# A change to a kernel

A Trainium2 kernel in Tile. Each change is traced through the code before it is run; then its result is given, and at the end why.

## The inputs

From the reference program:

~~~python
D_MODEL = 1024
BATCH = 1
SEQ = 1024
DEPTH = 2
DEC_BATCH = 8
DEC_SEQ = 1
PAST_LEN = 4096
PAGE_SIZE = 128
N_A_LAYERS = DEPTH // 2
N_B_LAYERS = DEPTH - N_A_LAYERS
EXPAND = 2
D_INNER = EXPAND * D_MODEL
A_HEAD = 64
A_HEADS = D_INNER // A_HEAD
DECAY_LORA = 64
ICLR_LORA = 64
VRES_LORA = 32
GN_EPS = A_HEAD * 1e-5
B_HEADS = 16
QK_NOPE = 128
QK_ROPE = 64
V_HEAD = D_INNER // B_HEADS
KV_LORA = 256
Q_LORA = 384
ROPE_THETA = 10000.0
Q_BLOCK = 128
NORM_EPS = 1e-6
ATTN_SCALE = (QK_NOPE + QK_ROPE) ** -0.5
kernel_name = 'yoco_rwkv7_mla_decoder_step'
F32 = jnp.float32
~~~

The reference program's inputs, by name, type and shape:

~~~text
x_prompt: float32 [1, 1024, 1024]
x_sample: float32 [8, 1, 1024]
state_wkv: float32 [1, 8, 32, 64, 64]
state_shift: float32 [1, 8, 1024]
cache_ckv: float32 [320, 128, 256]
cache_kpe: float32 [320, 128, 64]
page_table: int32 [8, 32]
a_norm_w: float32 [1, 1024]
a_mix: float32 [1, 6, 1024]
a_w_in: float32 [1, 4, 1024, 2048]
a_w0: float32 [1, 2048]
a_w1: float32 [1, 1024, 64]
a_w2: float32 [1, 64, 2048]
a_a0: float32 [1, 2048]
a_a1: float32 [1, 1024, 64]
a_a2: float32 [1, 64, 2048]
a_v0: float32 [0, 2048]
a_v1: float32 [0, 1024, 32]
a_v2: float32 [0, 32, 2048]
a_k_k: float32 [1, 2048]
a_k_a: float32 [1, 2048]
a_r_k: float32 [1, 32, 64]
a_lnx_w: float32 [1, 2048]
a_lnx_b: float32 [1, 2048]
a_w_out: float32 [1, 2048, 1024]
kv_in_norm_w: float32 [1024]
w_dkv: float32 [1024, 320]
kv_norm_w: float32 [256]
w_uk: float32 [256, 16, 128]
w_uv: float32 [256, 16, 128]
b_norm_w: float32 [1, 1024]
b_w_in: float32 [1, 1024, 2432]
b_q_norm_w: float32 [1, 384]
b_w_uq: float32 [1, 384, 3072]
b_w_out: float32 [1, 2048, 1024]
final_norm_w: float32 [1024]
~~~

## The kernel

This version passes the check below. Parts that the changes do not touch are left out, as marked.

~~~python
import math
from contextlib import ExitStack
import numpy as np
import concourse.bass as bass
import concourse.tile as tile
from concourse import mybir
from concourse.bass import ds, ts
from concourse._compat import with_exitstack
F32 = mybir.dt.float32
F32R = mybir.dt.float32r
BF16 = mybir.dt.bfloat16
I32 = mybir.dt.int32
AF = mybir.ActivationFunctionType
ALU = mybir.AluOpType
AX = mybir.AxisListType
PSUM = bass.MemoryType.PSUM
DRAM = bass.MemoryType.DRAM
P = 128
D = 1024
S = 1024
NB = 8
T = S + NB
DI = 2048
KT = D // P
KI = DI // P
H = 32
C = 32
NC = S // C
NQ = 344
# ... lines 30 to 47 left out
def tile_yoco(ctx, tc, A, O, dbg=None):
    nc = tc.nc
    V, G, ACT, PE, SY = nc.vector, nc.gpsimd, nc.scalar, nc.tensor, nc.sync
    def mm(out, lhsT, rhs, start, stop):
        PE.matmul(out, lhsT=lhsT, rhs=rhs, start=start, stop=stop)
    def mm3(out, lh, ll, rh, rl, first, last):
        mm(out, lh, rh, first, False)
        mm(out, lh, rl, False, False)
        mm(out, ll, rh, False, last)
    def hi(out, in_, eng=None):
        if eng is None:
            ACT.copy(out, in_)
        else:
            eng.tensor_copy(out, in_)
    def lo(out, in_, hi_, eng=None):
        (eng or V).tensor_tensor(out, in_, hi_.bitcast(F32), ALU.subtract)
# ... lines 64 to 66 left out
    xT_d = scr("xT_d", (KT, P, T))
    hT_d = scr("hT_d", (KT, P, T))
    rT_d = scr("rT_d", (KI, P, T))
    zT_d = scr("zT_d", (KI, P, T))
    ra_d = scr("ra_d", (KI, P, NC, 64))
    xz_d = scr("xz_d", (2, NC, 64, KI, P))
    v_d = scr("v_d", (2, S, 16, 64))
    vs_d = scr("vs_d", (NB, DI))
    oz_d = scr("oz_d", (KI, P, T))
    n_d = scr("n_d", (KI, 2, NC, C, C))
    u_d = scr("u_d", (8, P, C, C))
# ... lines 78 to 83 left out
    ident = ctab[:, C_ID:C_ID + 128]
# ... lines 85 to 103 left out
    cstA = ca.enter_context(tc.tile_pool(name="cstA", bufs=1))
    gC = cstA.tile([P, KI, NC], F32, name="gC")
    bon = cstA.tile([P, 8, H], F32, name="bon")
    osT = cstA.tile([P, KI, NB], F32, name="osT")
    rkb = cstA.tile([P, KI, 2], F32, name="rkb")
    SM = cstA.tile([P, 5, KI, NB], F32, name="SM")
    dxs = cstA.tile([P, KT, NB], F32, name="dxs")
    with tc.tile_pool(name="vl", bufs=1) as vl, tc.tile_pool(name="vp", bufs=1, space=PSUM) as vp:
# ... lines 112 to 133 left out
        pb = vp.tile([P, nB], F32, name="pb")
        PE.transpose(pb, rb, ident[:nB, :nB])
        V.tensor_copy(vecB, pb)
    def vA(name, t):
        i = v16.index(name) * 16 + t
        return vecA[:, i:i + 1]
    def vB(name, t):
        i = voff[name] + t
        return vecB[:, i:i + 1]
# ... lines 143 to 156 left out
    def merge(*gs):
        live = [[0.0, 1.0 / n, g] for g, n in gs]
        while live:
            x = min(live, key=lambda q: q[0])
            try:
                next(x[2])
                x[0] += x[1]
            except StopIteration:
                live.remove(x)
    def run(g):
        for _ in g:
            pass
    w_in = A["a_w_in"][0]
    def wcols(i, c0, n):
        return w_in[i][:, c0:c0 + n].rearrange("(k p) c -> p k c", p=P)
    def wsplit(pool, src, nk, n, nm, tag="w", bufs=2, rb=1, eng=None):
        raw = pool.tile([P, nk, n], F32, tag=tag + "r", name=nm + "r", bufs=rb)
        SY.dma_start(raw, src)
        a = pool.tile([P, nk, n], F32R, tag=tag + "h", name=nm + "h", bufs=bufs)
        b = pool.tile([P, nk, n], F32R, tag=tag + "l", name=nm + "l", bufs=bufs)
        hi(a, raw)
        lo(b, raw, a, eng or G)
        return a, b
    def phase_a():
        with ExitStack() as px:
            ps = px.enter_context(tc.tile_pool(name="psa", bufs=8, space=PSUM))
            def psum(name, tag="ps", bufs=None):
                return ps.tile([P, 512], F32, tag=tag, name=name, bufs=bufs)
            hx = px.enter_context(ExitStack())
            hp = hx.enter_context(tc.tile_pool(name="hp", bufs=1, side="right"))
# ... lines 187 to 189 left out
            lp = ax.enter_context(tc.tile_pool(name="lora", bufs=1))
            th = [lp.tile([P, T], F32R, name=f"th{i}") for i in range(2)]
            with tc.tile_pool(name="xin", bufs=1) as xp:
# ... lines 193 to 247 left out
            mp = ax.enter_context(tc.tile_pool(name="mixed", bufs=1))
            mh = [mp.tile([P, T], F32R, name=f"mh{k}") for k in range(KT)]
            ml = [mp.tile([P, T], F32R, name=f"ml{k}") for k in range(KT)]
            def make_mixed(mixt, i, again=False):
                for k in range(KT):
                    if again:
                        h_ = mixt.tile([P, T], F32, tag="h2", name=f"h2_{k}")
                        ACT.dma_start(h_, hT_d[k])
                        d_ = mixt.tile([P, T], F32, tag="d2", name=f"d2_{k}")
                        G.tensor_tensor(d_[:, 1:S], h_[:, 0:S - 1], h_[:, 1:S], ALU.subtract)
                        V.tensor_scalar(d_[:, 0:1], h_[:, 0:1], -1.0, None, ALU.mult)
                        V.tensor_copy(d_[:, S:T], dxs[:, k, :])
                    else:
                        h_, d_ = hT[k], dxT[k]
                    mf = mixt.tile([P, T], F32, tag="mf", name=f"mf{i}_{k}")
                    V.scalar_tensor_tensor(mf, d_, vB("a_mix", 8 * i + k), h_, ALU.mult, ALU.add)
                    hi(mh[k], mf)
                    lo(ml[k], mf, mh[k])
            nsl = [slice(n * NQ, (n + 1) * NQ) for n in range(3)]
            def proj(wh, wlo, cols, nm, kt_outer=False):
                out = [[psum(f"{nm}_{c}_{n}") for n in range(3)] for c in cols]
                items = [(i, n) for i in range(len(cols)) for n in range(3)]
                order = ([(k, i, n) for k in range(KT) for i, n in items] if kt_outer
                         else [(k, i, n) for i, n in items for k in range(KT)])
                for k, i, n in order:
                    c0 = cols[i]
                    mm3(out[i][n][:, :NQ], wh[:, k, c0:c0 + P], wlo[:, k, c0:c0 + P], mh[k][:, nsl[n]],
                        ml[k][:, nsl[n]], k == 0, k == KT - 1)
                return out
            with tc.tile_pool(name="w1p", bufs=1) as wp:
                w1 = wp.tile([P, KT, P], F32, name="w1")
# ... lines 279 to 283 left out
                        V.tensor_scalar(wm[:, k, ts(li, 64)], w1[:, k, ts(li, 64)], vB("a_mix", 8 * (4 + li) + k),
                                        None, ALU.mult)
# ... lines 286 to 292 left out
                acc = [psum(f"l{n}") for n in range(3)]
# ... lines 294 to 308 left out
            with tc.tile_pool(name="w2p", bufs=1) as wp, tc.tile_pool(name="mx2", bufs=2) as mixt:
                nxt = wsplit(wp, wcols(0, 0, 256), KT, 256, "wr0")
                make_mixed(mixt, 0)
                for cb in range(8):
                    wh, wlo = nxt
                    if cb < 7:
                        nxt = wsplit(wp, wcols(0, 256 * cb + 256, 256), KT, 256, f"wr{cb + 1}")
                    else:
                        nxt = wsplit(wp, wcols(2, 0, 256), KT, 256, "wv0")
                    ko = cb in (0, 7)
                    for j in range(1 if ko else 2):
                        for i, p3 in enumerate(proj(wh, wlo, [0, P] if ko else [j * P], f"r{cb}_{j}", ko)):
                            row = mixt.tile([P, T], F32, tag="mf", name=f"rr{cb}{i}{j}")
# ... lines 322 to 325 left out
                for cb in range(8):
                    wh, wlo = nxt
                    if cb < 7:
                        nxt = wsplit(wp, wcols(2, 256 * cb + 256, 256), KT, 256, f"wv{cb + 1}")
                    ko = cb in (0, 7)
# ... lines 331 to 341 left out
                    for tt, n in tts:
                        o_ = pv[tt // 2][:n, ts(tt % 2, 256)]
                        sl = slice(tt * P, tt * P + n)
                        vt = mixt.tile([P, 2, 2, 64], F32, tag="vt", name=f"vt{cb}_{tt}", bufs=4)
                        if tt < 8:
                            src = o_.rearrange("p (q s d) -> p s q d", q=2, s=2)
                            (V.tensor_copy if tt % 2 else ACT.copy)(vt[:n], src)
                            SY.dma_start(v_d[:, sl, 2 * cb:2 * cb + 2, :].rearrange("s t q d -> t s (q d)"),
                                         vt.rearrange("p s q d -> p s (q d)"))
                        else:
                            V.tensor_copy(vt[:n].rearrange("p s q d -> p (s q d)"), o_)
# ... lines 353 to 364 stand in the diff
                fl = lambda t_: t_.rearrange("p c t -> p (c t)")
                def kload(ct):
                    d = st[ct] = {}
                    d["w"] = wsplit(wp, wcols(1, P * ct, P), KT, P, f"wk{ct}")
                    raw = wp.tile([P, P], F32, tag="l2r", name=f"l2r{ct}", bufs=2)
                    SY.dma_start(raw[0:64], A["a_w2"][0][:, ts(ct, P)])
                    SY.dma_start(raw[64:128], A["a_a2"][0][:, ts(ct, P)])
                    s2 = [wp.tile([P, P], F32R, tag=f"l2h{i}", name=f"l2h{i}_{ct}", bufs=2) for i in range(2)]
                    l2 = wp.tile([P, P], F32R, tag="l2l", name=f"l2l{ct}", bufs=2)
# ... lines 374 to 379 left out
                    R = d["R"] = kp.tile([P, T], F32, tag="R", name=f"R{ct}")
                    SY.dma_start(R, rT_d[ct])
                def ua(ct):
                    d = st[ct]
                    d["TW"] = kp.tile([P, T], F32, tag="TW", name=f"TW{ct}")
                    d["TA"] = kp.tile([P, T], F32, tag="TA", name=f"TA{ct}", bufs=2)
                    for i, dst in enumerate((d["TW"], d["TA"])):
                        me = slice(64 * i, 64 * i + 64)
                        for n in range(3):
                            p_ = psum(f"u{i}_{ct}_{n}")
# ... lines 390 to 403 stand in the diff
                    for n in range(3):
# ... lines 405 to 445 stand in the diff
                    XS = kp.tile([P, NC, P], F32, tag="XS", name=f"XS{ct}")
                    nts = kp.tile([P, NC, C], F32, tag="nts", name=f"nts{ct}")
                    for g in range(4):
                        p_ = psum(f"sc{ct}_{g}")
                        p3 = p_.rearrange("p (q t) -> p q t", t=64)
                        for q in range(8):
                            c = 8 * g + q
                            mm(p3[64:128, q, :], BK[0:64, c, :], RA[0:64, c, :], True, True)
                            mm(p3[0:64, q, :], BK[64:128, c, :], RA[64:128, c, :], True, True)
                        cs = slice(8 * g, 8 * g + 8)
# ... lines 456 to 461 stand in the diff
                            PE.transpose(p_[:, ts(m, P)], BK[:, 8 * g + 2 * m:8 * g + 2 * m + 2, :], ident)
                        v4 = p_.rearrange("p (m s d) -> p m s d", m=4, s=2)
                        x4 = XS[:, 8 * g:8 * g + 8, 0:64].rearrange("p (m u) d -> p m u d", u=2)
                        for u in range(2):
# ... lines 466 to 540 stand in the diff
        V.tensor_reduce(m, y, AX.X, ALU.add)
        V.tensor_scalar(m, m, 1.0 / 64, None, ALU.mult)
        yield
        G.tensor_tensor(y, y, bc(m), ALU.subtract)
        yield
        yield
        ACT.activation(sq, y, AF.Square)
        yield
        V.tensor_reduce(rs, sq, AX.X, ALU.add)
        V.tensor_scalar(rs, rs, 1.0 / 64, GN_EPS, ALU.mult, ALU.add)
        yield
        ACT.activation(rs, rs, AF.Sqrt)
        yield
        V.reciprocal(rs, rs)
        V.tensor_tensor(y, y, bc(rs), ALU.mult)
        yield
    def sample_step(sp, psum):
        vs = sp.tile([P, 5, 2, 64], F32, name="vs")
# ... lines 559 to 562 left out
        vv = sp.tile([P, 2, 64], F32, name="vv")
        lw = sp.tile([P, P], F32, name="lw")
        rk = sp.tile([P, 2, 64], F32, name="rk")
        for q in range(16):
            rows = slice(8 * q, 8 * q + 8)
            SY.dma_start(vv[rows].rearrange("p a b -> p (a b)"), vs_d[:, ts(q, P)])
            ACT.dma_start(lw[rows], A["a_lnx_w"][0:1, ts(q, P)].to_broadcast([NB, P]))
            SY.dma_start(rk[rows].rearrange("p a b -> p (a b)"),
                         A["a_r_k"][:, 2 * q:2 * q + 2, :].rearrange("o h d -> o (h d)").to_broadcast([NB, P]))
        yield
# ... lines 573 to 589 stand in the diff
                G.tensor_tensor(st, st, bv(W_), ALU.mult)
# ... lines 591 to 597 stand in the diff
                G.tensor_tensor(tmp, bk(sa), bv(B_), ALU.mult)
                yield
# ... lines 600 to 610 stand in the diff
        t2 = sp.tile([P, 2, 64], F32, name="t2s")
        yield from group_norm(y, m, rs, t2, P)
        V.tensor_tensor(y, y, lw.rearrange("p (a b) -> p a b", a=2), ALU.mult)
        V.tensor_tensor(t2, vs[:, R_], vs[:, K_], ALU.mult)
        V.tensor_tensor(t2, t2, rk, ALU.mult)
        V.tensor_reduce(m, t2, AX.X, ALU.add)
        V.tensor_tensor(t2, vv, m.unsqueeze(2).to_broadcast([P, 2, 64]), ALU.mult)
        V.tensor_tensor(y, y, t2, ALU.add)
# ... lines 619 to 630 stand in the diff
            lnw = xp.tile([P, DI], F32, name="lnw")
            ACT.dma_start(lnw, A["a_lnx_w"].to_broadcast([P, DI]))
            for s_ in range(2):
                rows = slice(64 * s_, 64 * s_ + 64)
                for i in range(NX):
                    (V if i % 2 else G).tensor_copy(
                        XZ[s_][i][rows, :, 0:64],
                        ident[rows, 64 * s_:64 * s_ + 64].unsqueeze(1).to_broadcast([64, 16, 64]))
                V.memset(ST[s_][0], 0.0)
                V.memset(ST[s_][1], 0.0)
            def psum(tag, name, bufs):
                return ps.tile([P, 512], F32, tag=tag, name=name, bufs=bufs)
            Us = {}
            def load(c):
# ... lines 645 to 653 left out
                src = u_d.rearrange("q (j c) a t -> c j a q t", j=4)[c]
# ... lines 655 to 661 left out
            def step(c):
                B, ci = divmod(c, 4)
# ... lines 664 to 668 left out
                if ci == 0:
                    ys[B] = w2.tile([P, 16, 2, 64], F32, tag="y", name=f"y{B}")
# ... lines 671 to 674 left out
                for g in range(2):
                    rh = w2.tile([P, 4, 64], F32, tag=f"rh{g}", name=f"rhs{c}_{g}")
                    for h in range(16 * g, 16 * g + 16):
                        j, q, s_ = h % 4, h // 4, h % 2
# ... lines 679 to 682 left out
                for g in range(2):
                    for h in range(16 * g, 16 * g + 16):
                        j, q = h % 4, h // 4
                        mm(pa[ts(j, 32), q, :], U[ts(j, 32), q, :], rhs[g][ts(j, 32), q - 4 * g, :], True, True)
                    for j in range(4):
                        sl = slice(4 * g, 4 * g + 4)
                        t_ = cur[0][64:96] if j % 2 == 0 else cur[1][0:32]
                        d = t_.rearrange("p (q two) d -> p q two d", two=2)[:, sl, j // 2, :]
                        (V.tensor_copy if j % 2 else ACT.copy)(d, pa[ts(j, 32), sl, :])
# ... lines 692 to 698 stand in the diff
                        rows = slice(64 * s_, 64 * s_ + 64)
                        qs = slice(8 * g, 8 * g + 8)
                        V.tensor_tensor(nx[s_][rows, qs, :], y3[0:64],
# ... lines 702 to 761 stand in the diff
                dst = O[2][0, 0].rearrange("(q two s) v k -> s two v q k", two=2, s=2)[s_]
                for t_ in range(2):
                    SY.dma_start(dst[t_], so[ts(t_, 64)])
    def rstd_row(out, acc, n, pre="", newton=True):
# ... lines 766 to 772 stand in the diff
            w_ = A[wname][0]
            def ldw(oc):
                out = []
                for hf in range(2):
                    raw = wp.tile([P, 8, P], F32, tag="raw", name=f"{wname}r{oc}{hf}")
                    SY.dma_start(raw, w_[ts(hf, D), ts(oc, P)].rearrange("(k p) c -> p k c", p=P))
                    a = wp.tile([P, 8, P], F32R, tag=f"h{hf}", name=f"{wname}h{oc}{hf}", bufs=1)
                    b = wp.tile([P, 8, P], F32R, tag=f"l{hf}", name=f"{wname}l{oc}{hf}", bufs=1)
                    hi(a, raw)
                    lo(b, raw, a, G)
                    out.append((a, b))
                return out
# ... lines 785 to 790 stand in the diff
                if resid_d is not None:
                    SY.dma_start(x1T[:, oc, :], resid_d[oc])
                w2_ = ldw(oc)
                for n in range(3):
                    p_ = ps.tile([P, 512], F32, tag="ps", name=f"{wname}p{oc}{n}")
                    sl = slice(n * NQ, (n + 1) * NQ)
                    for k in range(KI):
                        a, b = w2_[k // 8]
                        mm3(p_[:, :NQ], a[:, k % 8], b[:, k % 8], oh[k][:, sl], ol[k][:, sl], k == 0, k == KI - 1)
                    V.tensor_tensor(x1T[:, oc, sl], p_[:, :NQ], x1T[:, oc, sl], ALU.add)
                sq = wp.tile([P, T], F32, tag="row", name=f"{wname}sq{oc}")
                ACT.activation(sq, x1T[:, oc, :], AF.Square)
                for n in range(3):
                    sl = slice(n * NQ, (n + 1) * NQ)
                    mm(acc[n][:, :NQ], ones, sq[:, sl], oc == 0, oc == KT - 1)
    def phase_b():
        with ExitStack() as px:
            sx = px.enter_context(tc.tile_pool(name="sx", bufs=1))
            xx = px.enter_context(ExitStack())
            xr = xx.enter_context(tc.tile_pool(name="xres", bufs=1, side="right"))
            x1T = xr.tile([P, KT, T], F32, name="x1T")
# ... lines 812 to 818 stand in the diff
                kc = xr2.tile([P, 2, T], F32R, name="kc")
                kl = xr2.tile([P, 2, T], F32R, name="kl")
                kph = xr2.tile([P, T], F32R, name="kph")
                kpl = xr2.tile([P, T], F32R, name="kpl")
                cks = sx.tile([P, 2, NB], F32, name="cks")
                kps = sx.tile([64, NB], F32, name="kps")
                ckn = sx.tile([NB, KVL], F32, name="ckn")
# ... lines 826 to 828 left out
                with ExitStack() as bx:
                    mp = bx.enter_context(tc.tile_pool(name="bm", bufs=1, side="right"))
                    wp = bx.enter_context(tc.tile_pool(name="bw", bufs=2, side="right"))
                    cx = bx.enter_context(ExitStack())
                    rp = cx.enter_context(tc.tile_pool(name="br", bufs=1, side="right"))
                    ps = bx.enter_context(tc.tile_pool(name="psb", bufs=8, space=PSUM))
                    def psum(name):
                        return ps.tile([P, 512], F32, tag="ps", name=name)
                    def split_x(rp, wn):
                        h_, l_ = [], []
                        for k in range(KT):
                            t_ = rp.tile([P, T], F32, tag="t", name=f"{wn}t{k}", bufs=2)
# ... lines 841 to 856 left out
                    def proj(wab, xh, xl, n_out, nm):
                        out = []
                        for n in range(3):
                            p_ = psum(f"{nm}_{n}")
                            sl = slice(n * NQ, (n + 1) * NQ)
                            for k in range(KT):
                                mm3(p_[:n_out, :NQ], wab[0][:, k, :n_out], wab[1][:, k, :n_out], xh[k][:, sl], xl[k][:, sl],
                                    k == 0, k == KT - 1)
                            out.append(p_)
                        return out
# ... lines 867 to 870 left out
                    for c in range(2):
                        p3 = proj(wload(A["w_dkv"], c * P, P, f"dkv{c}"), xh, xl, P, f"dkv{c}")
# ... lines 873 to 875 left out
                    p3 = proj(wload(A["w_dkv"], 2 * P, 64, "dkv2"), xh, xl, 64, "dkv2")
                    kp = rp.tile([64, T], F32, name="kp")
# ... lines 878 to 891 left out
                    acc = [psum(f"ca{n}") for n in range(3)]
# ... lines 893 to 924 left out
                    rp = bx.enter_context(tc.tile_pool(name="br2", bufs=1, side="right"))
# ... lines 926 to 958 left out
                with ExitStack() as bx:
                    wp = bx.enter_context(tc.tile_pool(name="aw", bufs=1))
                    hp = bx.enter_context(tc.tile_pool(name="ah", bufs=1))
# ... lines 962 to 970 left out
                    def psum(name):
                        return ps.tile([P, 512], F32, tag="ps", name=name, bufs=2)
# ... lines 973 to 1039 left out
                        vh = hp.tile([P, 8, 256], F32R, tag="vh", name=f"vh{hp_}")
# ... lines 1041 to 1097 left out
            xr = px.enter_context(tc.tile_pool(name="xres2", bufs=1, side="right"))
            x1T = xr.tile([P, KT, T], F32, name="x1Tb")
            RS = xr.tile([P, T], F32, name="RSb")
            with tc.tile_pool(name="psA5", bufs=1, space=PSUM) as pa, tc.tile_pool(name="psA6", bufs=5, space=PSUM) as pb:
# ... lines 1102 to 1104 left out
            with tc.tile_pool(name="fin", bufs=2) as fp, tc.tile_pool(name="psF", bufs=4, space=PSUM) as pf:
# ... lines 1106 to 1118 left out
            sp = px.enter_context(tc.tile_pool(name="sa", bufs=1))
            lp = px.enter_context(tc.tile_pool(name="sl", bufs=2))
# ... lines 1121 to 1163 left out
                acc = ps.tile([P, 512], F32, tag="acc", name=f"sacc{J}", bufs=2)
# ... lines 1165 to 1225 left out
                acc = ps.tile([P, 512], F32, tag="acc", name=f"oacc{b}", bufs=2)
# ... lines 1227 to 1229 left out
                    vh = lp.tile([P, 4, KVL], F32R, tag="vh", name=f"vh{b}{J}")
# ... lines 1231 to 1283 left out
    inv = (10000.0 ** (-np.arange(32) / 32.0)).astype(np.float32)
# ... lines 1285 to 1310 left out
~~~

## The check

Each version is built for the chip and then run in the instruction-level simulator with its race detector on. The run must end, and the outputs must be finite and agree with the reference within bounds. A version can fail by a data race, a semaphore race, a deadlock, NaN or inf, wrong values, a read of memory that it has not written, or a refusal by the build. The simulator fills memory that was never written with NaN and refuses most reads of bytes that still belong to an earlier tile. Tile gives a tile its slot at its first write; tiles of one tag take their slots in the order in which the code first writes them, while other ready work may be reordered; a deadlock over slots is found when the kernel is built.

## Change 1, to the kernel above

~~~diff
--- before.py
+++ after.py
@@ -353,12 +353,12 @@
                             SY.dma_start(vs_d[:, ts(cb, 256)], vt[:n].rearrange("p s q d -> p (s q d)"))
                 make_mixed(mixt, 1)
             hx.close()
+            ivp = px.enter_context(tc.tile_pool(name="ivp", bufs=1, side="right"))
             with tc.tile_pool(name="kp", bufs=1) as kp, tc.tile_pool(name="w3p", bufs=1) as wp:
                 Wp = kp.tile([P, NC, 33], F32, name="Wp")
                 Wi = kp.tile([P, NC, 33], F32, name="Wi")
-                E0 = kp.tile([P, NC, 33], F32, name="E0")
-                for t_ in (Wp, Wi, E0):
-                    V.memset(t_, 0.0)
+                E0 = kp.tile([P, NC, 33], BF16, name="E0")
+                V.memset(E0, 0.0)
                 V.memset(E0[:, :, 0:1], 1.0)
                 st = {}
                 c3 = lambda t_: t_[:, :S].rearrange("p (c t) -> p c t", t=C)
@@ -390,14 +390,28 @@
                             mm(p_[:, :NQ], d["s2"][i], th[i][:, nsl[n]], True, False)
                             mm(p_[:, :NQ], d["l2"][me], th[i][me, nsl[n]], False, True)
                             ACT.activation(dst[:, nsl[n]], p_[:, :NQ], AF.Tanh, bias=dv[:, i, ct:ct + 1], scale=0.5)
+                        yield
                 def kproj(ct):
                     d = st[ct]
                     K = d["K"] = kp.tile([P, T], F32, tag="K", name=f"K{ct}", bufs=2)
-                    p3 = proj(d["w"][0], d["w"][1], [0], f"k{ct}", ct in (0, KI - 1))[0]
-                    for n in range(3):
-                        ACT.copy(K[:, nsl[n]], p3[n][:, :NQ])
                     SQ = d["SQ"] = kp.tile([P, T], F32, tag="SQ", name=f"SQ{ct}")
-                    ACT.activation(SQ, K, AF.Square, scale=vA("a_k_k", ct))
+                    w = d["w"]
+                    if ct == 0:
+                        p3 = proj(w[0], w[1], [0], f"k{ct}", True)[0]
+                        for n in range(3):
+                            ACT.copy(K[:, nsl[n]], p3[n][:, :NQ])
+                            ACT.activation(SQ[:, nsl[n]], p3[n][:, :NQ], AF.Square, scale=vA("a_k_k", ct))
+                        yield
+                    else:
+                        for n in range(3):
+                            p_ = psum(f"k{ct}_{n}")
+                            for k in range(KT):
+                                mm3(p_[:, :NQ], w[0][:, k], w[1][:, k], mh[k][:, nsl[n]], ml[k][:, nsl[n]],
+                                    k == 0, k == KT - 1)
+                                if k % 4 == 3:
+                                    yield
+                            ACT.copy(K[:, nsl[n]], p_[:, :NQ])
+                            ACT.activation(SQ[:, nsl[n]], p_[:, :NQ], AF.Square, scale=vA("a_k_k", ct))
                 def norm(ct):
                     d = st[ct]
                     RN = d["RN"] = kp.tile([P, T], F32, tag="RN", name=f"RN{ct}")
@@ -405,41 +419,57 @@
                         p_ = psum(f"ss{ct}_{n}")
                         mm(p_[:, :NQ], blk, d["SQ"][:, nsl[n]], True, True)
                         V.tensor_scalar(RN[:, nsl[n]], p_[:, :NQ], 1e-24, None, ALU.max)
+                    yield
                     ACT.activation(RN, RN, AF.Ln)
                     ACT.activation(RN, RN, AF.Exp, scale=-0.5)
+                    yield
                 def decay(ct):
                     d = st[ct]
                     TW = d["TW"]
+                    for t_ in (Wp, Wi):
+                        V.memset(t_[:, :, 0:1], 0.0)
                     ACT.activation(Wp[:, :, 1:33], c3(TW), AF.Exp, bias=cneg, scale=-0.5 * CDEC)
                     ACT.activation(Wi[:, :, 1:33], c3(TW), AF.Exp, bias=cpos, scale=0.5 * CDEC)
                     ACT.activation(SM[:, 1, ct, :], TW[:, S:T], AF.Exp, bias=cneg, scale=-0.5 * CDEC)
-                    Gm = d["Gm"] = kp.tile([P, NC, 33], F32, tag="Gm", name=f"Gm{ct}")
-                    Gi = d["Gi"] = kp.tile([P, NC, 33], F32, tag="Gi", name=f"Gi{ct}")
-                    V.tensor_tensor_scan(fl(Gm), fl(Wp), fl(E0), 0.0, ALU.mult, ALU.add)
-                    V.tensor_tensor_scan(fl(Gi), fl(Wi), fl(E0), 0.0, ALU.mult, ALU.add)
-                    V.tensor_copy(gC[:, ct, :], Gm[:, :, 32])
-                def mid(ct):
+                    yield
+                    V.tensor_tensor_scan(fl(Wp), fl(Wp), fl(E0), 0.0, ALU.mult, ALU.add)
+                    V.tensor_tensor_scan(fl(Wi), fl(Wi), fl(E0), 0.0, ALU.mult, ALU.add)
+                    V.tensor_copy(gC[:, ct, :], Wp[:, :, 32])
+                    yield
+                def mid1(ct):
                     d = st[ct]
-                    K, RN, TA, R, Gm, Gi = (d[x] for x in ("K", "RN", "TA", "R", "Gm", "Gi"))
-                    KK = d["SQ"]
-                    GG = kp.tile([P, T], F32, tag="GG", name=f"GG{ct}")
+                    K, TA, R = (d[x] for x in ("K", "TA", "R"))
+                    GG = d["GG"] = kp.tile([P, T], F32, tag="GG", name=f"GG{ct}")
                     RA = d["RA"] = kp.tile([P, NC, 64], F32, tag="RA", name=f"RA{ct}")
                     BK = d["BK"] = kp.tile([P, NC, 64], F32, tag="BK", name=f"BK{ct}")
                     V.tensor_scalar(GG, TA, dv[:, 2, ct:ct + 1], dv[:, 3, ct:ct + 1], ALU.mult, ALU.add)
                     V.tensor_scalar(TA, TA, -0.5, -0.5, ALU.mult, ALU.add)
+                    yield
                     V.tensor_tensor(GG, GG, K, ALU.mult)
-                    V.tensor_tensor(BK[:, :, 32:64], c3(GG), Gi[:, :, 1:33], ALU.mult)
-                    V.tensor_tensor(RA[:, :, 0:32], c3(R), Gm[:, :, 1:33], ALU.mult)
+                    yield
+                    V.tensor_tensor(BK[:, :, 32:64], c3(GG), Wi[:, :, 1:33], ALU.mult)
+                    yield
+                    V.tensor_tensor(RA[:, :, 0:32], c3(R), Wp[:, :, 1:33], ALU.mult)
+                    yield
+                def mid2(ct):
+                    d = st[ct]
+                    K, RN, TA, R, GG, RA, BK = (d[x] for x in ("K", "RN", "TA", "R", "GG", "RA", "BK"))
+                    KK = RN
                     V.scalar_tensor_tensor(KK, K, vA("a_k_k", ct), RN, ALU.mult, ALU.mult)
+                    yield
+                    V.tensor_tensor(RA[:, :, 32:64], c3(KK), Wp[:, :, 0:32], ALU.mult)
+                    yield
                     V.tensor_tensor(TA, TA, KK, ALU.mult)
-                    V.tensor_tensor(RA[:, :, 32:64], c3(KK), Gm[:, :, 0:32], ALU.mult)
-                    V.tensor_tensor(BK[:, :, 0:32], c3(TA), Gi[:, :, 1:33], ALU.mult)
-                    V.tensor_copy(SM[:, 0, ct, :], R[:, S:T])
-                    V.tensor_copy(SM[:, 2, ct, :], KK[:, S:T])
-                    V.tensor_copy(SM[:, 3, ct, :], TA[:, S:T])
-                    V.tensor_copy(SM[:, 4, ct, :], GG[:, S:T])
+                    yield
+                    V.tensor_tensor(BK[:, :, 0:32], c3(TA), Wi[:, :, 1:33], ALU.mult)
+                    yield
+                    G.tensor_copy(SM[:, 0, ct, :], R[:, S:T])
+                    G.tensor_copy(SM[:, 2, ct, :], KK[:, S:T])
+                    G.tensor_copy(SM[:, 3, ct, :], TA[:, S:T])
+                    G.tensor_copy(SM[:, 4, ct, :], GG[:, S:T])
                     G.tensor_tensor(R, R, GG, ALU.mult)
                     SY.dma_start(ra_d[ct], RA)
+                    yield
                 def score(ct):
                     d = st.pop(ct)
                     RA, BK, RK = d["RA"], d["BK"], d["R"]
@@ -456,6 +486,10 @@
                         V.tensor_tensor(XS[:, cs, 64:128], p3, wmask.unsqueeze(1).to_broadcast([P, 8, 64]), ALU.mult)
                         ACT.copy(nts[64:96, cs, :], p3[64:96, :, 32:64])
                         ACT.copy(nts[0:32, cs, :], p3[0:32, :, 32:64])
+                        yield
+                    for s_ in range(2):
+                        r0 = 64 - 64 * s_
+                        SY.dma_start(n_d[ct, s_].rearrange("c s t -> s c t"), nts[r0:r0 + 32])
                     for g in range(4):
                         p_ = psum(f"tr{ct}_{g}")
                         for m in range(4):
@@ -466,75 +500,80 @@
                             src = slice(64 * u, 64 * u + 64)
                             ACT.copy(x4[64:128, :, u, :], v4[src, :, 0, :])
                             ACT.copy(x4[0:64, :, u, :], v4[src, :, 1, :])
+                        yield
                     for s_ in range(2):
                         r0 = 64 - 64 * s_
-                        SY.dma_start(n_d[ct, s_].rearrange("c s t -> s c t"), nts[r0:r0 + 32])
                         SY.dma_start(xz_d[s_][:, :, ct, :].rearrange("c r t -> r c t"), XS[r0:r0 + 64])
                     pb_ = psum(f"bo{ct}")
                     for i in range(8):
                         mm(pb_[:, 2 * i:2 * i + 2], RK[:, ts(i, P)], rkb[:, ct, :], True, True)
                     V.tensor_copy(bon[:, :, 2 * ct:2 * ct + 2], pb_[:, 0:16].rearrange("p (i s) -> p i s", s=2))
+                    yield
+                def chain(*gs):
+                    for g in gs:
+                        yield from g
+                def nothing():
+                    return
+                    yield
                 kload(0)
-                ua(0)
-                kproj(0)
-                decay(0)
+                run(ua(0))
+                run(kproj(0))
+                run(decay(0))
+                pend = nothing()
                 for ct in range(KI):
                     more = ct < KI - 1
                     if more:
                         kload(ct + 1)
-                        ua(ct + 1)
-                    norm(ct)
-                    if more:
-                        kproj(ct + 1)
-                    mid(ct)
-                    if more:
-                        decay(ct + 1)
-                    score(ct)
-            with tc.tile_pool(name="w4p", bufs=1) as wp, tc.tile_pool(name="mx4", bufs=1) as mixt, \
-                    tc.tile_pool(name="inv", bufs=2) as ip, tc.tile_pool(name="sp", bufs=1) as sp:
-                def zgen():
-                    nxt = wsplit(wp, wcols(3, 0, 256), KT, 256, "wz0", eng=V)
-                    make_mixed(mixt, 3, again=True)
-                    for cb in range(8):
-                        wh, wlo = nxt
-                        if cb < 7:
-                            nxt = wsplit(wp, wcols(3, 256 * cb + 256, 256), KT, 256, f"wz{cb + 1}", eng=V)
-                        ko = cb == 0
-                        for j in range(1 if ko else 2):
-                            for i, p3 in enumerate(proj(wh, wlo, [0, P] if ko else [j * P], f"z{cb}_{j}", ko)):
-                                row = mixt.tile([P, T], F32, tag="zrow", name=f"zz{cb}{i}{j}", bufs=2)
-                                for n in range(3):
-                                    ACT.activation(row[:, nsl[n]], p3[n][:, :NQ], AF.Silu)
-                                ACT.dma_start(zT_d[2 * cb + (i if ko else j)], row)
-                            yield
-                merge((zgen(), 15), (inverse(ip), 130), (sample_step(sp, psum), 50))
-    def inverse(ip):
-        for q in range(0, 8, 2):
-            ns, xs_, tms = [], [], []
-            for u in range(2):
-                N_ = ip.tile([P, C, C], F32, tag="N", name=f"N{q + u}")
-                SY.dma_start(N_.rearrange("p a b -> p (a b)"),
-                             n_d[2 * (q + u):2 * (q + u) + 2].rearrange("k s c a b -> (k s c) (a b)"))
-                X_ = ip.tile([P, C, C], F32, tag="X", name=f"X{q + u}")
-                xf = X_.rearrange("p a b -> p (a b)")
-                V.memset(xf, 0.0)
-                V.memset(xf[:, 0:1024:33], 1.0)
-                ns.append(N_)
-                xs_.append(X_)
-                tms.append(ip.tile([P, C * C // 4], F32, tag="Xt", name=f"Xt{q + u}"))
+                    front = [ua(ct + 1)] if more else []
+                    inv = inverse(ivp, (ct - 2) // 2) if ct >= 2 and ct % 2 == 0 else None
+                    if inv is not None:
+                        pend = inv
+                    half = (x for x in [0])
+                    def body(ct=ct, more=more):
+                        if more:
+                            yield from ua(ct + 1)
+                        yield from norm(ct)
+                        if more:
+                            yield from interleave(kproj(ct + 1), 6, chain(mid1(ct), mid2(ct)), 9)
+                            yield from decay(ct + 1)
+                        else:
+                            yield from chain(mid1(ct), mid2(ct))
+                        yield from score(ct)
+                    n = 0
+                    for _ in body():
+                        n += 1
+                        if n % 2 == 0:
+                            next(pend, None)
+                    if ct % 2 == 1:
+                        run(pend)
+    def interleave(g1, n1, g2, n2):
+        live = [[0.0, 1.0 / n1, g1], [0.0, 1.0 / n2, g2]]
+        while live:
+            x = min(live, key=lambda q: q[0])
+            try:
+                next(x[2])
+                x[0] += x[1]
+                yield
+            except StopIteration:
+                live.remove(x)
+    def inverse(ip, q):
+        N_ = ip.tile([P, C, C], F32, tag="N", name=f"N{q}")
+        SY.dma_start(N_.rearrange("p a b -> p (a b)"),
+                     n_d[2 * q:2 * q + 2].rearrange("k s c a b -> (k s c) (a b)"))
+        X_ = ip.tile([P, C, C], F32, tag="X", name=f"X{q}")
+        xf = X_.rearrange("p a b -> p (a b)")
+        G.memset(xf, 0.0)
+        G.memset(xf[:, 0:1024:33], 1.0)
+        tm = ip.tile([P, C * C // 4], F32, tag="Xt", name=f"Xt{q}")
+        yield
+        for s_ in range(C - 1):
+            a, b = s_ + 1, C - 1 - s_
+            t3 = tm[:, :a * b].rearrange("p (a b) -> p a b", b=b)
+            V.tensor_tensor(t3, N_[:, s_:s_ + 1, s_ + 1:].to_broadcast([P, a, b]),
+                            X_[:, 0:a, s_:s_ + 1].to_broadcast([P, a, b]), ALU.mult)
+            V.tensor_tensor(X_[:, 0:a, s_ + 1:], X_[:, 0:a, s_ + 1:], t3, ALU.add)
             yield
-            for s_ in range(C - 1):
-                a, b = s_ + 1, C - 1 - s_
-                for N_, X_, tm in zip(ns, xs_, tms):
-                    t3 = tm[:, :a * b].rearrange("p (a b) -> p a b", b=b)
-                    V.tensor_tensor(t3, N_[:, s_:s_ + 1, s_ + 1:].to_broadcast([P, a, b]),
-                                    X_[:, 0:a, s_:s_ + 1].to_broadcast([P, a, b]), ALU.mult)
-                for N_, X_, tm in zip(ns, xs_, tms):
-                    t3 = tm[:, :a * b].rearrange("p (a b) -> p a b", b=b)
-                    V.tensor_tensor(X_[:, 0:a, s_ + 1:], X_[:, 0:a, s_ + 1:], t3, ALU.add)
-                yield
-            for u in range(2):
-                SY.dma_start(u_d[q + u], xs_[u])
+        SY.dma_start(u_d[q], X_)
     def group_norm(y, m, rs, sq, n):
         g = y.shape[1]
         bc = lambda t_: t_.unsqueeze(2).to_broadcast([n, g, 64])
@@ -573,17 +612,17 @@
         y = sp.tile([P, 2, 64], F32, name="ys")
         R_, W_, KK_, B_, K_ = range(5)
         for j in range(2):
-            for vh in range(2):
-                st = sp.tile([P, 32, 64], F32, tag="st", name=f"S{j}{vh}")
-                tmp = sp.tile([P, 32, 64], F32, tag="tm", name=f"tm{j}{vh}")
-                tm2 = sp.tile([P, 32, 64], F32, tag="tm2", name=f"tn{j}{vh}")
-                sa = sp.tile([P, 32], F32, tag="sa", name=f"sa{j}{vh}")
+            for vh in range(4):
+                st = sp.tile([P, 16, 64], F32, tag="st", name=f"S{j}{vh}")
+                tmp = sp.tile([P, 16, 64], F32, tag="tm", name=f"tm{j}{vh}")
+                tm2 = sp.tile([P, 16, 64], F32, tag="tm2", name=f"tn{j}{vh}")
+                sa = sp.tile([P, 16], F32, tag="sa", name=f"sa{j}{vh}")
                 src = A["state_wkv"][0]
                 for q in range(16):
                     SY.dma_start(st[8 * q:8 * q + 8].rearrange("p v k -> p (v k)"),
-                                 src[:, 2 * q + j, 32 * vh:32 * vh + 32, :].rearrange("b v k -> b (v k)"))
-                bv = lambda i: vs[:, i, j, :].unsqueeze(1).to_broadcast([P, 32, 64])
-                bk = lambda t_: t_.unsqueeze(2).to_broadcast([P, 32, 64])
+                                 src[:, 2 * q + j, 16 * vh:16 * vh + 16, :].rearrange("b v k -> b (v k)"))
+                bv = lambda i: vs[:, i, j, :].unsqueeze(1).to_broadcast([P, 16, 64])
+                bk = lambda t_: t_.unsqueeze(2).to_broadcast([P, 16, 64])
                 yield
                 G.tensor_tensor(tmp, st, bv(KK_), ALU.mult)
                 yield
@@ -591,7 +630,7 @@
                 yield
                 V.tensor_reduce(sa, tmp, AX.X, ALU.add)
                 yield
-                G.tensor_tensor(tm2, bk(vv[:, j, 32 * vh:32 * vh + 32]), bv(K_), ALU.mult)
+                G.tensor_tensor(tm2, bk(vv[:, j, 16 * vh:16 * vh + 16]), bv(K_), ALU.mult)
                 yield
                 G.tensor_tensor(st, st, tm2, ALU.add)
                 yield
@@ -600,11 +639,11 @@
                 G.tensor_tensor(st, st, tmp, ALU.add)
                 yield
                 for q in range(16):
-                    SY.dma_start(O[6][0][:, 2 * q + j, 32 * vh:32 * vh + 32, :].rearrange("b v k -> b (v k)"),
+                    SY.dma_start(O[6][0][:, 2 * q + j, 16 * vh:16 * vh + 16, :].rearrange("b v k -> b (v k)"),
                                  st[8 * q:8 * q + 8].rearrange("p v k -> p (v k)"))
                 G.tensor_tensor(tm2, st, bv(R_), ALU.mult)
                 yield
-                V.tensor_reduce(y[:, j, 32 * vh:32 * vh + 32], tm2, AX.X, ALU.add)
+                V.tensor_reduce(y[:, j, 16 * vh:16 * vh + 16], tm2, AX.X, ALU.add)
                 yield
         m = sp.tile([P, 2], F32, name="ms")
         rs = sp.tile([P, 2], F32, name="rss")
@@ -619,12 +658,14 @@
         p_ = psum("sto")
         PE.transpose(p_[:, :P], y.rearrange("p a b -> p (a b)"), ident)
         V.tensor_copy(osT.rearrange("p a b -> p (a b)"), p_[:, :P])
-    NX = 4
+    NX = 3
     def phase_r():
         with ExitStack() as px:
             xp = px.enter_context(tc.tile_pool(name="xz", bufs=1))
             w2 = px.enter_context(tc.tile_pool(name="r2", bufs=2))
             w1 = px.enter_context(tc.tile_pool(name="r1", bufs=1))
+            zp = px.enter_context(tc.tile_pool(name="zp", bufs=1))
+            sp = px.enter_context(tc.tile_pool(name="spl", bufs=1))
             ps = px.enter_context(tc.tile_pool(name="psr", bufs=1, space=PSUM))
             XZ = [[xp.tile([P, 16, P], F32, name=f"xz{s_}_{i}") for i in range(NX)] for s_ in range(2)]
             ST = [[xp.tile([P, 16, 64], F32, name=f"st{s_}_{i}") for i in range(2)] for s_ in range(2)]
@@ -692,7 +733,7 @@
                     yield
                 for g in range(2):
                     for s_ in range(2):
-                        y3 = psum("sy", f"sy{c}_{g}{s_}", 4).rearrange("p (q d) -> p q d", d=64)
+                        y3 = psum("sy", f"sy{c}_{g}{s_}", 3).rearrange("p (q d) -> p q d", d=64)
                         for q in range(8):
                             a = 8 * g + q
                             mm(y3[0:96, q, :], X2[s_][:, a, 0:96], cur[s_][:, a, :], True, True)
@@ -702,60 +743,111 @@
                                         gC[rows, qs, c:c + 1].to_broadcast([64, 8, 64]), ALU.mult)
                         ACT.copy(y[ts(ci, 32), qs, s_, :], y3[64:96])
                         yield
+            HZ = T // 2
+            QZ = HZ // 2
+            def zgen():
+                for hf in range(2):
+                    c0 = HZ * hf
+                    zh, zl = [], []
+                    for k in range(KT):
+                        h_ = zp.tile([P, HZ + 1], F32, tag="h2", name=f"h2_{hf}{k}")
+                        if hf == 0:
+                            V.memset(h_[:, 0:1], 0.0)
+                            SY.dma_start(h_[:, 1:], hT_d[k][:, 0:HZ])
+                        else:
+                            SY.dma_start(h_, hT_d[k][:, HZ - 1:T])
+                        d_ = zp.tile([P, HZ], F32, tag="d2", name=f"d2_{hf}{k}")
+                        V.tensor_tensor(d_, h_[:, 0:HZ], h_[:, 1:], ALU.subtract)
+                        if hf:
+                            V.tensor_copy(d_[:, HZ - NB:], dxs[:, k, :])
+                        V.scalar_tensor_tensor(d_, d_, vB("a_mix", 24 + k), h_[:, 1:], ALU.mult, ALU.add)
+                        a = zp.tile([P, HZ], F32R, tag=f"zh{k}", name=f"zh{hf}{k}")
+                        b = zp.tile([P, HZ], F32R, tag=f"zl{k}", name=f"zl{hf}{k}")
+                        hi(a, d_)
+                        lo(b, d_, a)
+                        zh.append(a)
+                        zl.append(b)
+                        if hf:
+                            yield
+                    for ct in range(KI):
+                        wh, wlo = wsplit(zp, wcols(3, P * ct, P), KT, P, f"wz{hf}_{ct}", eng=V)
+                        row = zp.tile([P, HZ], F32, tag="zrow", name=f"zrow{hf}_{ct}", bufs=2)
+                        for n in range(2):
+                            p_ = psum("z", f"z{hf}_{ct}_{n}", 2)
+                            sl = ts(n, QZ)
+                            for k in range(KT):
+                                mm3(p_[:, :QZ], wh[:, k], wlo[:, k], zh[k][:, sl], zl[k][:, sl], k == 0, k == KT - 1)
+                                if k % 4 == 3:
+                                    yield
+                            ACT.activation(row[:, sl], p_[:, :QZ], AF.Silu)
+                        SY.dma_start(zT_d[ct][:, c0:c0 + HZ], row)
             def out_block(B):
                 y = ys.pop(B)
-                vb = w1.tile([P, 16, 2, 64], F32, tag="vb", name=f"vb{B}")
-                for s_ in range(2):
-                    SY.dma_start(vb[:, :, s_], v_d[s_, ts(B, P)])
-                zb = w1.tile([P, 16, P], F32, tag="zb", name=f"zb{B}")
-                SY.dma_start(zb, zT_d[:, :, ts(B, P)].rearrange("a p t -> p a t"))
-                m = w2.tile([P, 32], F32, tag="m", name=f"m{B}")
-                rs = w2.tile([P, 32], F32, tag="rs", name=f"rs{B}")
-                sq = w1.tile([P, 32, 64], F32, tag="sq", name=f"sq{B}")
-                v3 = vb.rearrange("p q s d -> p (q s) d")
-                yield from group_norm(y.rearrange("p q s d -> p (q s) d"), m, rs, sq, P)
-                yf = y.rearrange("p q s d -> p (q s d)")
-                G.tensor_tensor(v3, v3, bon[:, B, :].unsqueeze(2).to_broadcast([P, H, 64]), ALU.mult)
-                yield
-                G.tensor_tensor(yf, yf, lnw, ALU.mult)
-                yield
-                yield
-                V.tensor_tensor(y, y, vb, ALU.add)
-                yield
-                oz = sq.rearrange("p a b -> p (a b)").rearrange("p (a b) -> p a b", b=P)
-                for g in range(4):
-                    p_ = psum("tr", f"ot{B}_{g}", 2)
-                    for q in range(4):
-                        PE.transpose(p_[:, ts(q, P)], yf[:, ts(4 * g + q, P)], ident)
-                    for q in range(4):
-                        a = 4 * g + q
-                        V.scalar_tensor_tensor(oz[:, a, :], p_[:, ts(q, P)], vA("a_lnx_b", a), zb[:, a, :],
-                                               ALU.add, ALU.mult)
-                    yield
-                SY.dma_start(oz_d[:, :, ts(B, P)].rearrange("a p t -> p a t"), oz)
+                for hf in range(2):
+                    ps8 = slice(8 * hf, 8 * hf + 8)
+                    vb = w1.tile([P, 8, 2, 64], F32, tag="vb", name=f"vb{B}{hf}")
+                    for s_ in range(2):
+                        SY.dma_start(vb[:, :, s_], v_d[s_, ts(B, P), ps8, :])
+                    m = w2.tile([P, 16], F32, tag="m", name=f"m{B}{hf}")
+                    rs = w2.tile([P, 16], F32, tag="rs", name=f"rs{B}{hf}")
+                    sq = w1.tile([P, 16, 64], F32, tag="sq", name=f"sq{B}{hf}")
+                    v3 = vb.rearrange("p q s d -> p (q s) d")
+                    y3 = y[:, ps8].rearrange("p q s d -> p (q s) d")
+                    yf = y[:, ps8].rearrange("p q s d -> p (q s d)")
+                    yield from group_norm(y3, m, rs, sq, P)
+                    G.tensor_tensor(v3, v3, bon[:, B, ts(hf, 16)].unsqueeze(2).to_broadcast([P, 16, 64]), ALU.mult)
+                    yield
+                    G.tensor_tensor(yf, yf, lnw[:, ts(hf, 1024)], ALU.mult)
+                    yield
+                    yield
+                    V.tensor_tensor(y[:, ps8], y[:, ps8], vb, ALU.add)
+                    yield
+                    oz = sq.rearrange("p a b -> p (a b)").rearrange("p (a b) -> p a b", b=P)
+                    for g in range(2):
+                        p_ = psum("tr", f"ot{B}_{hf}{g}", 1)
+                        for q in range(4):
+                            PE.transpose(p_[:, ts(q, P)], yf[:, ts(4 * g + q, P)], ident)
+                        for q in range(4):
+                            a = 8 * hf + 4 * g + q
+                            ACT.activation(oz[:, 4 * g + q, :], p_[:, ts(q, P)], AF.Identity, bias=vA("a_lnx_b", a))
+                        yield
+                    SY.dma_start(oz_d[8 * hf:8 * hf + 8, :, ts(B, P)].rearrange("a p t -> p a t"), oz)
             loadv(0)
             for c in range(NX - 1):
                 load(c)
-            zs = w1.tile([P, KI, NB], F32, tag="zs", name="zs")
-            ACT.dma_start(zs, zT_d[:, :, S:T].rearrange("a p t -> p a t"))
-            for a in range(KI):
-                V.scalar_tensor_tensor(osT[:, a, :], osT[:, a, :], vA("a_lnx_b", a), zs[:, a, :], ALU.add, ALU.mult)
-            ACT.dma_start(oz_d[:, :, S:T].rearrange("a p t -> p a t"), osT)
-            def steps(B):
+            def sgen():
+                yield from sample_step(sp, lambda n: psum("tr", n, 1))
+                for a in range(KI):
+                    V.tensor_scalar(osT[:, a, :], osT[:, a, :], vA("a_lnx_b", a), None, ALU.add)
+                SY.dma_start(oz_d[:, :, S:T].rearrange("a p t -> p a t"), osT)
+            def rblock(B):
                 for c in range(4 * B, 4 * B + 4):
                     loadv(c + 1)
                     load(c + NX - 1)
                     yield from step(c)
+            def take(g, n):
+                for _ in range(n):
+                    if next(g, self_end) is self_end:
+                        return
+                    yield
+            self_end = object()
+            sg = sgen()
+            zg = zgen()
+            for _ in range(24):
+                next(zg)
             for B in range(8):
+                gs = [(rblock(B), 32), (take(zg, 17), 17)]
+                gs.append((take(sg, 22), 22))
                 if B:
-                    merge((steps(B), 32), (out_block(B - 1), 20))
-                else:
-                    run(steps(B))
+                    gs.append((out_block(B - 1), 28))
+                merge(*gs)
+            run(zg)
+            run(sg)
             run(out_block(7))
             for s_ in range(2):
                 rows = slice(64 * s_, 64 * s_ + 64)
                 so = w1.tile([P, 8, 64], F32, tag="so", name=f"so{s_}")
-                p_ = psum("sy", f"fin{s_}", 4)
+                p_ = psum("sy", f"fin{s_}", 3)
                 for q in range(8):
                     PE.transpose(p_[:, ts(q, 64)], ST[s_][0][rows, 2 * q:2 * q + 2, :], ident[rows, rows])
                 V.tensor_copy(so.rearrange("p a b -> p (a b)"), p_)
@@ -766,7 +858,7 @@
         for i in range(3):
             ACT.activation(out[:, i * NQ:(i + 1) * NQ], acc[i][:, :NQ], AF.Ln, bias=epsc, scale=1.0 / n)
         ACT.activation(out, out, AF.Exp, scale=-0.5)
-    def out_proj(src_d, wname, x1T, acc, ps, resid_d=None):
+    def out_proj(src_d, wname, x1T, acc, ps, resid_d=None, gate_d=None):
         with tc.tile_pool(name=wname + "o", bufs=1) as op, tc.tile_pool(name=wname + "w", bufs=2) as wp:
             oh = [op.tile([P, T], F32R, name=f"{wname}oh{k}") for k in range(KI)]
             ol = [op.tile([P, T], F32R, name=f"{wname}ol{k}") for k in range(KI)]
@@ -785,6 +877,10 @@
             for k in range(KI):
                 row = wp.tile([P, T], F32, tag="row", name=f"{wname}row{k}")
                 ACT.dma_start(row, src_d[k])
+                if gate_d is not None:
+                    zrow = wp.tile([P, T], F32, tag="zrow", name=f"{wname}z{k}", bufs=1)
+                    SY.dma_start(zrow, gate_d[k])
+                    V.tensor_tensor(row, row, zrow, ALU.mult)
                 hi(oh[k], row)
                 lo(ol[k], row, oh[k])
             for oc in range(KT):
@@ -812,7 +908,7 @@
             RS = xr.tile([P, T], F32, name="RS")
             with tc.tile_pool(name="psA3", bufs=1, space=PSUM) as pa, tc.tile_pool(name="psA4", bufs=5, space=PSUM) as pb:
                 acc = [pa.tile([P, 512], F32, name=f"acc{i}") for i in range(3)]
-                out_proj(oz_d, "a_w_out", x1T, acc, pb, xT_d)
+                out_proj(oz_d, "a_w_out", x1T, acc, pb, xT_d, zT_d)
                 rstd_row(RS, acc, D)
             with ExitStack() as ax:
                 xr2 = ax.enter_context(tc.tile_pool(name="xr2", bufs=1))
~~~

### Trace

1. The diff, hunk by hunk.
   - Phase A setup: new SBUF pool `ivp` (bufs=1, right side) opened after `hx.close()`. `E0` becomes BF16, and the full memsets of `Wp` and `Wi` go.
   - `ua` and `kproj` become generators. `kproj` for ct>0 takes one "ps" bank per n and squares straight from PSUM into `SQ`.
   - `norm` gains yields. In `decay` the scans run in place in `Wp`/`Wi`, so `Gm`/`Gi` are gone. `mid` is split into `mid1`/`mid2`, with `KK = RN`. The SM copies move to G.
   - `score`: yields are added, and the n_d DMA comes earlier, before the transposes.
   - Driver: `body`, `pend`, `inverse(ivp, (ct - 2) // 2)`. The old merge of zgen, inverse and sample_step is removed. `inverse` now takes one q.
   - `sample_step`: four 16-row quarters instead of two 32-row halves.
   - `phase_r`: NX is 3, with pools `zp` and `spl`. Tag "sy" has 3 bufs, "z" has 2, "tr" has 1. `zgen` runs in halves of 516, `out_block` runs in halves, and the gate moves out.
   - `out_proj`: `gate_d` multiplies in zT_d.

2. `E0`, `Wp`, `Wi`. `E0` is fully written by `V.memset(E0, 0.0)` and then column 0. Is every column of `Wp` written now that the full memset is gone? `V.memset(t_[:, :, 0:1], 0.0)` covers column 0 and the two Exp activations cover 1:33, so all 33 are written. After the first in-place scan column 0 holds 1.0, and the memset restores 0.0 at every `decay`. The scan therefore restarts each chunk at 0·x+1 = 1. The scan writes each element at the address it has just read, so there is no forward overlap. 0 and 1 are exact in bf16, and the scan output is F32. This closes.

3. Lifetimes at ct=0, 1 and 15. `decay(ct+1)` overwrites `Wp` after the interleave has exhausted both generators, so the reads in `mid1(ct)` and `mid2(ct)` (`Wp[:, :, 0:32]`, `Wi[:, :, 1:33]`) come before it in program order. `KK = RN` is written over its own input elementwise. `RN{ct+1}` first writes in the next `norm`, after `mid2`. `SQ{ct+1}` is first written after `norm(ct)` has read `SQ{ct}`. `TA` and `K` have two slots, and `TW{ct}` is read in the previous iteration's `decay`. `R{ct+1}` waits for `score(ct)`, whose bonus matmuls need no later tile. At ct=15 the else branch runs `mid1` and `mid2`. No cycle is visible.

4. `kproj` arithmetic: three banks of 344 columns each (1376 bytes, within 2 KiB). Each accumulation group has its own "ps" tile, so interleaved work does not open a second group in that bank. Reads by ACT and writes by PE on one tile are ordered by Tile. G's copies into SM read SBUF only (`R`, `KK`, `TA`, `GG`), which is legal because the Trainium skill's GPSIMD page bars only PSUM.

5. n_d to inverse. `score(ct)` writes n_d[ct, 0] and n_d[ct, 1]. `inverse(ivp, q)` reads `n_d[2 * q:2 * q + 2]`.
   - ct=2: q=0 reads n_d[0:2], written by `score(0)` and `score(1)` in earlier iterations.
   - ct=8: q=3 reads n_d[6:8], also done.
   - ct=14: q=6 reads n_d[12:14], done.

   `run(pend)` at ct=3, 5, ..., 15 finishes each generator, so u_d[0] through u_d[6] are written by `SY.dma_start(u_d[q], X_)`. At ct=1 `pend` is `nothing()`.

6. Is q=7 reached? The condition is `ct >= 2 and ct % 2 == 0` with ct in range(16). The largest such ct is 14, giving (14-2)//2 = 6. At ct=15 `inv` is None and `run(pend)` finishes q=6. After the loop the next printed line is `def interleave`, so no further call follows. The old `inverse(ip)` looped `for q in range(0, 8, 2)` with two each, covering 0 to 7. The new function has a different signature, and its only caller in the diff is the driver. Unchanged left-out lines belong to the version where `inverse` took one argument, so they cannot supply the call with q=7. u_d[7] has no writer.

7. Is u_d[7] read? `u_d = scr("u_d", (8, P, C, C))`, and `load(c)` builds `src = u_d.rearrange("q (j c) a t -> c j a q t", j=4)[c]`, which keeps q over all eight. `step(c)` runs `for h in range(16 * g, 16 * g + 16)` with `q = h // 4`. For h = 28..31, q=7, and `mm(pa[ts(j, 32), q, :], U[ts(j, 32), q, :], ...)` consumes it. The DRAM scratch was never written there, so the simulator holds NaN. The products land in `pa`, are copied into `cur[..]` and reach `y3`, then the states ST, `y`, oz_d and the output state O[2]. This happens from c=0, on every schedule.

8. PSUM of `phase_r`. The tag sum changes by 4→3 for "sy", 2→1 for "tr" and +2 for "z", so the total is unchanged. `QZ` = 258 columns is 1032 bytes, inside a bank.

9. `zgen`. HZ = 516. Half 0 takes h rows 0..515 with a zero in front. Half 1 takes `hT_d[k][:, 515:1032]`, 517 columns, matching HZ+1. The last 8 `d_` columns are replaced by `dxs`. The difference h[t-1]-h[t] matches `make_mixed`. Yields are 64 + 8 + 64 = 136 and the takes are 24 + 8·17 = 160, so it ends early. `take` handles that through `self_end`, which is bound before any `next`. The first 24 `next` calls are safe.

10. `out_block` and gate. oz is now (y+bias) without z, and `out_proj` multiplies by zT_d[k], all 1032 columns of which `zgen` writes as 516+516. The sample columns get the bias add in `sgen` and the gate in `out_proj`. `oz_d[8*hf:8*hf+8]` covers both halves. The ACT bias is a [P,1] pointer operand, which is legal. The `sample_step` quarters 16·vh with vh<4 cover 64 values.

11. SBUF growth in `phase_r`. `zp` holds 2068+2064+33024+4128+20480 = 61764 bytes and `spl` about 17 KiB, against one fewer XZ pair (16384 bytes) and halved `vb` and `sq` with `zb` gone. The `cst` pool and the U tiles are left out, so the total cannot be formed. Visible items stay near 185 KiB of about 208 KiB, so a refusal is possible but not shown.

12. Weighing. The certain fault is the missing q=7 inverse: u_d[7] is read unwritten and feeds matmuls for heads 28 to 31. A DRAM copy carries the NaN onward, so the likeliest face is NaN in the values rather than a refusal at the read. A refusal over space is the lesser risk. The forecast is NaN.

Verdict before the run: it produces NaN or inf (chance of passing: 3 in 100).

### Result

The version produced NaN or inf.

~~~text
NonfiniteError: u_d_67 has 1024 nan elements, 12.5%
~~~

## Trying a fix

Steps 6 and 7 found this fault. The 12.5% in the message is one q of the eight in `u_d_67`; its 1024 elements fit one j of the rearranged read, 32·32 values at q=7. A repair has to supply `inverse(ivp, 7)` once `score(15)` is traced.

~~~diff
--- before.py
+++ after.py
@@ -547,4 +547,5 @@
                     if ct % 2 == 1:
                         run(pend)
+                run(inverse(ivp, KI // 2 - 1))
     def interleave(g1, n1, g2, n2):
         live = [[0.0, 1.0 / n1, g1], [0.0, 1.0 / n2, g2]]
~~~

`KI // 2 - 1` is 7, so the added call reads n_d[14:16] after both scores and writes u_d[7], the only missing eighth. It reuses the single slots of `ivp`, whose q=6 generator is already finished, so it adds no space and no cycle over slots. The build had already accepted the space. The main remaining risk is a fault in the later part of `phase_r` or in the gate of `out_proj`, which the NaN read kept hidden. Chance of passing: 86 in 100.

The patched version passed the check.

The pass confirms that the missing block was the only fault that the check reports. The patch cures it: u_d[7] is now computed, and no part of the change is given up. The added call shares its trips with no `body()`, as there is no later ct. The reading of 1024 elements as one j is a guess at the left-out lines of `load`. The patched version was not run on a chip.

## Why change 1 failed

Every block of a scratch that a reader takes needs a writer before the read; the check states that memory never written holds NaN. Before the change, `for q in range(0, 8, 2)` with two blocks a trip wrote all eight blocks by its own bounds, whatever the ct loop did. A chip would be harmed too: heads 28 to 31 would multiply by whatever that DRAM held. That follows from the code; it was not run.

The trace in hindsight. Step 6 decided it, and step 7 correctly follows the missing block into heads 28 to 31.

Step 12 is false in "A DRAM copy carries the NaN onward, so the likeliest face is NaN in the values rather than a refusal at the read": the message names the scratch `u_d_67` itself, so the NaN was caught there and not in a value computed from it. For the same reason the run did not reach the path that step 7 draws onward through `pa`, `cur` and `y3` to the outputs.

Step 11 left the space total open because of left-out lines. The failing version got past the build, and the patched version, with the same pools, passed, which settles that doubt and the lesser risk of step 12. Step 6 also rests on an inference about left-out lines, which the message and the pass bear out.

To carry over. When one loop over all blocks is replaced by calls spread through another loop with a lag, list the block index for every trip, the last included, and compare the set with what the reader of the scratch takes.
